# A change to a kernel

A Trainium2 kernel in raw Bass. Each change is traced through the code before it is run; then its result is given, and at the end why.

## The inputs

From the reference program:

~~~python
D_MODEL = 1024
BATCH = 1
SEQ = 256
DEPTH = 2
N_RET_HEADS = 4
RET_HEAD_DIM = 128
RET_WIDTH = N_RET_HEADS * RET_HEAD_DIM
POOL_WINDOWS = (2, 4, 8, 16)
POOL_GROUP_DIM = 128
POOL_WIDTH = len(POOL_WINDOWS) * POOL_GROUP_DIM
MIX_WIDTH = RET_WIDTH + POOL_WIDTH
IN_WIDTH = 4 * RET_WIDTH + POOL_WIDTH
CHUNK = 128
ROPE_BASE = 10000.0
CONV_WIDTH = 31
D_FF = -(-8 * D_MODEL // (3 * 256)) * 256
EPS = 1e-6
N_EVEN = (DEPTH + 1) // 2
N_ODD = DEPTH // 2
N_MIXERS = 2
CONV_WIDTH_2 = 3
HEAD_DIM = 64
N_Q_HEADS = D_MODEL // HEAD_DIM
N_KV_HEADS = 4
GROUP = N_Q_HEADS // N_KV_HEADS
WINDOW = 128
BLOCK = 128
D_FF_2 = ((8 * D_MODEL // 3 + 255) // 256) * 256
QKV_WIDTH = (N_Q_HEADS + 2 * N_KV_HEADS) * HEAD_DIM
N_CONV_LAYERS = (DEPTH + 1) // 2
N_ATTN_LAYERS = DEPTH // 2
_drawn_inputs = setup_inputs
def setup_inputs(seed=0):
    out = dict(first_inputs(seed))
    for name, value in second_inputs(seed + 1).items():
        if name != "x":
            out[name + "_2"] = value
    return out
def setup_inputs(seed=0):
    import zlib
    import numpy as np
    out = dict(_drawn_inputs(seed))
    spreads = {}
    factors = {'conv_b_pw1': 7.315,
     'conv_b_dw': 3.604,
     'conv_ln_b': 7.818,
     'conv_b_pw2': 4.713,
     'attn_q_gain_2': 5.508,
     'attn_k_gain_2': 7.588,
     'attn_sinks_2': 74.83}
    for name, (base, spread) in spreads.items():
        noise = np.random.default_rng([zlib.crc32(name.encode()), seed]).standard_normal(out[name].shape)
        drawn = base * np.exp(spread * noise) if base else spread * noise
        out[name] = __import__('jax').numpy.asarray(drawn.astype(out[name].dtype))
    for name, factor in factors.items():
        out[name] = (out[name] * factor).astype(out[name].dtype)
    return out
~~~

## The kernel

This version passes the check below. Parts that the changes do not touch are left out, as marked.

~~~python
from contextlib import ExitStack
import numpy as np
import concourse.bass as bass
from concourse import mybir
F32 = mybir.dt.float32
F32R = mybir.dt.float32r
I32 = mybir.dt.int32
ALU = mybir.AluOpType
ACT = mybir.ActivationFunctionType
AX = mybir.AxisListType
P = 128
D = 1024
T = 256
KD = D // P
# ... lines 15 to 25 left out
N_RET = 5
# ... lines 27 to 38 left out
C_ID, C_DEC, C_NEG, C_COR, C_MASK = 0, 128, 128 + 1024, 1536, 1600
# ... lines 40 to 49 left out
G_QK, G_V, G_U, G_G, G_MO = 0, 64, 96, 128, 160
# ... lines 51 to 66 left out
def upto(g):
    assert g in MARKS
    return int(MARKED[g])
def stretch(ap, axis, n):
    shape = list(ap.shape)
    shape.insert(axis, n)
    return ap.unsqueeze(axis).broadcast_to(shape)
def halves(ap):
    return ap.rearrange("p (a b) -> p a b", a=2)
# ... lines 76 to 89 left out
RET_ORDER = (4, 5, 6, 7, 0, 1, 2, 3)
LAST_LATE = (0, 1, 2, 3, 4, 5, 6, 8, 9, 10, 11, 12, 13, 14, 7, 15)
# ... lines 92 to 117 left out
    before = {key: order[n - 4] if n >= 4 else (("s", 2, 0), ("x", 0, 0), ("x", 1, 0), ("w", 1, 0))[n]
              for n, key in enumerate(order)}
# ... lines 120 to 130 left out
        self.sem, self.n = sem, 0
# ... lines 132 to 135 left out
def model_kernel(nc, w, poolw, xT, pos, cols, rows, consts, shifts, out):
    ctx = ExitStack()
    with ctx:
        def sb(name, shape, dt=F32):
            return ctx.enter_context(nc.sbuf_tensor(name, shape, dt))
        def sem(name):
            return ctx.enter_context(nc.semaphore(name))
# ... lines 143 to 146 left out
        x2 = sb("x2", [P, KD, 2, T], F32R)
        f2 = sb("f2", [P, KF, 2, T], F32R)
        xh, xl, fh, fl = x2[:, :, 0, :], x2[:, :, 1, :], f2[:, :, 0, :], f2[:, :, 1, :]
# ... lines 150 to 155 left out
        rbc = sb("rbc", [P, T])
# ... lines 157 to 160 left out
        st = sb("st", [P, 6, 2])
# ... lines 162 to 164 left out
        banks = ctx.enter_context(nc.psum_tensor("banks", [P, 8, 512], F32))
        ident = cst[:, C_ID:C_ID + P]
# ... lines 167 to 169 left out
        s_hi, s_lo, s_tiles = sem("hi"), sem("lo"), sem("tiles")
# ... lines 171 to 174 left out
        s_dg, s_spread, s_rbc = sem("dg"), sem("spread"), sem("rbc")
        s_fh, s_fl = sem("fh"), sem("fl")
        dv, pl = Own(sem("dve_own")), Own(sem("pool_own"))
        def colv(name, i):
            return col[:, COLS[name] + i:COLS[name] + i + 1]
        def scratch(off, n):
            return scr[:, off:off + n]
# ... lines 182 to 224 left out
        def early_hi(e, k):
            e.wait_ge(s_first[max(k // 2 + 1, min(k, 1)) if k else 0], 16)
            e.activation(early_half(hi_t, k), early_raw(k), ACT.Copy).then_inc(s_hi if k % 2 else s_hi_half, 1)
        def early_lo(e, k):
            e.wait_ge(s_hi if k % 2 else s_hi_half, k // 2 + 1)
            e.tensor_tensor(early_half(lo_t, k), early_raw(k), early_half(hi_t, k).bitcast(F32),
                            ALU.subtract).then_inc(s_lo if k % 2 else s_lo_half, 1)
        def split_hi(e, p):
            arrived(e, p)
            if p >= RING:
                e.wait_ge(s_tiles, upto(8 * (p - RING) + 7))
            e.activation(hi_t[:, p % RING, :], raw_of(p), ACT.Copy).then_inc(s_hi, 1)
        def split_lo(e, p):
            if p >= RING:
                e.wait_ge(s_tiles, upto(8 * (p - RING) + 7))
            e.wait_ge(s_hi, p + 1)
            e.tensor_tensor(lo_t[:, p % RING, :], raw_of(p), hi_t[:, p % RING, :].bitcast(F32),
                            ALU.subtract).then_inc(s_lo, 1)
# ... lines 243 to 251 left out
        def act_xh(e, i, k):
            if i:
                e.wait_ge(s_h, h_done(i, k))
            e.activation(xh[:, k, :], h[:, k, :], ACT.Copy, scale=gain(i, k)).then_inc(s_xh, 1)
        def dve_xl(e, i, k):
            e.wait_ge(s_xh, x_done(i, k))
            e.scalar_tensor_tensor(xl[:, k, :], h[:, k, :], gain(i, k), xh[:, k, :].bitcast(F32), ALU.mult,
                                   ALU.subtract).then_inc(s_xl, 1)
        def act_square(e, i, k):
            two = i == 4
            for n, (dst, by) in enumerate(((ssum, {}), (ssum2, {"scale": colv("fin_g", k)}))[:1 + two]):
# ... lines 263 to 286 left out
        def tile(e, g, dst, k, parts, first, last, arrives=None):
            slot, r = piece(e, g)
            c = slice(r * P, (r + 1) * P)
            if r == 0:
                e.wait_ge(s_hi, g // 8 + 1)
            if arrives:
                e.wait_ge(*arrives[0])
            e.matmul(dst, hi_t[:, slot, c], parts[:, k, 0, :], start=first, stop=False, skip_group_check=True)
            if arrives:
                e.wait_ge(*arrives[1])
            e.matmul(dst, hi_t[:, slot, c], parts[:, k, 1, :], start=False, stop=False, skip_group_check=True)
            if r == 0:
                e.wait_ge(s_lo, g // 8 + 1)
            m = e.matmul(dst, lo_t[:, slot, c], parts[:, k, 0, :], start=False, stop=last, skip_group_check=True)
            if g in MARKS:
                m.then_inc(s_tiles, 1)
        def broad_run(e, g, to, ks, parts, last_k, arrives=None, order=None, low_to=None, low_first=False):
            n = len(to)
            def high():
                for j in order or range(n):
# ... lines 307 to 312 left out
                    m = e.matmul(halves(banks[:, to[j], :]), hi_t[:, slot, r * P:(r + 1) * P], parts[:, ks[j], :, :],
                                 start=ks[j] == 0 and not low_first, stop=low_first and ks[j] == last_k, skip_group_check=True)
                    if low_first and g + j in MARKS:
                        m.then_inc(s_tiles, 1)
                if low_to is not None:
                    m.then_inc(s_high_sums, 1)
            def low():
                own = low_to is not None
                for j in range(n):
                    slot, r = piece(e, g + j)
                    if r == 0:
                        e.wait_ge(s_lo, (g + j) // 8 + 1)
                    m = e.matmul(banks[:, low_to if own else to[j], 0:T], lo_t[:, slot, r * P:(r + 1) * P], parts[:, ks[j], 0, :],
                                 start=(own or low_first) and ks[j] == 0, stop=not low_first and ks[j] == last_k,
                                 skip_group_check=True)
                    if not low_first and g + j in MARKS:
                        m.then_inc(s_tiles, 1)
            if low_first:
                low()
                high()
            else:
                high()
                low()
        def strip(e, g, dsts, k, first, last, arrives=None):
            slot, r = piece(e, g)
            c = slice(r * P, (r + 4) * P)
            for i in range(2):
                t = slice(i * P, (i + 1) * P)
                if r == 0 and i == 0:
                    e.wait_ge(s_hi, g // 8 + 1)
                if arrives and i == 0:
                    e.wait_ge(*arrives[0])
                e.matmul(dsts[i], xh[:, k, t], hi_t[:, slot, c], start=first, stop=False, skip_group_check=True)
                if arrives and i == 0:
                    e.wait_ge(*arrives[1])
                e.matmul(dsts[i], xl[:, k, t], hi_t[:, slot, c], start=False, stop=False, skip_group_check=True)
                if r == 0 and i == 0:
                    e.wait_ge(s_lo, g // 8 + 1)
                m = e.matmul(dsts[i], xh[:, k, t], lo_t[:, slot, c], start=False, stop=last, skip_group_check=True)
            if g + 3 in MARKS:
                m.then_inc(s_tiles, 1)
        def x_of(i, k):
            return (s_xh, x_done(i, k)), (s_xl, x_done(i, k))
        def f_of(s, n):
            return (s_fh, f_done(s, n)), (s_fl, f_done(s, n))
# ... lines 358 to 366 left out
        def dve_mean(e, i):
            e.wait_ge(s_col_sums, i + 1)
            m = e.tensor_scalar(st[:, 0, :], banks[:, rms_bank(i), 0:2], 1.0 / D, EPS, ALU.mult, ALU.add)
            if i == 4:
                m = e.tensor_scalar(st[:, 2, :], banks[:, rms_bank(i), 2:4], 1.0 / D, None, ALU.mult)
            m.then_inc(s_mean, 1)
        def pool_pow(e, i):
            e.wait_ge(s_mean, i + 1)
            e.tensor_tensor(st[:, 1, :], st[:, 0, :], mh[:, 0:2], ALU.pow).then_inc(s_pow, 1)
        def dve_dg(e, i):
            e.wait_ge(s_pow, i + 1)
            for n in range(4 if i == 4 else 2):
                src = st[:, 3 if i == 4 and n < 2 else 1, n % 2:n % 2 + 1]
                e.tensor_scalar(dg4[:, n, :], ident, src, None, ALU.mult).then_inc(s_dg, 1)
# ... lines 381 to 385 left out
        def dve_rbc(e, i):
            e.wait_ge(s_spread, RBC_AT[i] + 1)
            e.tensor_copy(rbc[:, :], banks[:, rms_bank(i), 0:T]).then_inc(s_rbc, 1)
# ... lines 389 to 391 left out
        t_ring = [scratch(n * 512, 512) for n in range(3)]
        s_ring = [scratch(1536 + n * T, T) for n in range(2)]
        m_ring = [scratch(2048 + n * T, T) for n in range(2)]
        b_ring = [scratch(2560 + n * 512, 512) for n in range(2)]
        def pair_of(u, half):
            return banks[:, PAIRS[u % 3]:PAIRS[u % 3] + 2, half * T:(half + 1) * T]
        def pe_ffn(e, f):
            i, g0, s = 2 * f + 1, G_FFN[f], 2 * f + 1
            both = [PAIRS[v] + t for v in range(WIDE) for t in range(2)]
            for first, n in ((0, 2), (2, 2), (4, 2), (6, 1), (7, 1)):
                broad_run(e, g0 + 4 * first, both * n, [k for k in range(first, first + n) for _ in both], x2, KD - 1,
                          lambda k: x_of(i, k))
            for u in range(WIDE, KF):
# ... lines 405 to 408 left out
                broad_run(e, g0 + 16 * u, [PAIRS[u % 3]] * KD + [PAIRS[u % 3] + 1] * KD, [*range(KD), *range(KD)], x2, KD - 1,
# ... lines 410 to 418 left out
        def dve_ffn(e, f):
# ... lines 420 to 423 left out
            def low(u):
                e.wait_ge(s_fh, f_done(s, u))
                e.tensor_tensor(fl[:, u, :], m_ring[u % 2], fh[:, u, :].bitcast(F32), ALU.subtract).then_inc(s_fl, 1)
            def add(u):
                e.wait_ge(s_side, KF * f + u + 1)
                e.tensor_tensor(halves(t_ring[u % 3]), pair_of(u, 0), halves(b_ring[u % 2]), ALU.add).then_inc(s_up, 1)
# ... lines 430 to 436 left out
            for u in range(KF):
# ... lines 438 to 441 left out
                both = halves(t_ring[u % 3])
                e.wait_ge(s_up, KF * f + u + 1)
                e.tensor_tensor(both, both, stretch(rbc[:, :], 1, 2), ALU.mult).then_inc(s_scaled, 1)
                if u == KF - 1:
# ... lines 446 to 448 left out
                    low(u - 1)
                    low(u)
# ... lines 451 to 453 left out
                if u:
                    gate(u - 1)
                    lo_to(e, c + (11 if u > 1 else 3))
                    low(u - 1)
            for n in range(KD):
# ... lines 459 to 462 left out
                else:
                    e.wait_ge(s_tiles, upto(c - 1))
# ... lines 465 to 468 left out
                if n == KD - 1:
# ... lines 470 to 472 left out
                    e.wait_ge(s_tiles, upto(c - 1))
# ... lines 474 to 482 left out
        def act_ffn(e, f):
            i, g0, s = 2 * f + 1, G_FFN[f], 2 * f + 1
            def high(u):
                e.wait_ge(s_gated, KF * f + u + 1)
                e.activation(fh[:, u, :], m_ring[u % 2], ACT.Copy).then_inc(s_fh, 1)
            def side(u):
                e.wait_ge(s_tiles, upto(g0 + 16 * max(u, 1) + 15))
                if u >= 2:
                    e.wait_ge(s_up, KF * f + u - 1)
                e.activation(halves(b_ring[u % 2]), pair_of(u, 1), ACT.Copy).then_inc(s_side, 1)
# ... lines 493 to 495 left out
            for u in range(KF):
# ... lines 497 to 505 left out
                e.activation(s_ring[u % 2], t_ring[u % 3][:, 0:T], ACT.Silu).then_inc(s_silu, 1)
# ... lines 507 to 528 left out
        def pe_out_blocks(e, s, g0, n_outer, order, first, last):
            for b in range(first, last):
                pe_out_block(e, s, g0, n_outer, order, b % 8, b // 8)
# ... lines 532 to 535 left out
        def dve_out(e, s, g0, n_outer, bias=None):
# ... lines 537 to 541 left out
            for pair in range(4):
                c = g0 + 8 * n_outer + (8 - n_outer) * (2 * pair + 2)
                lo_to(e, c)
                e.wait_ge(s_tiles, upto(c - 1))
                ps = banks[:, OUT_BANKS[pair], :]
                if bias is None:
                    both = h[:, 2 * pair:2 * pair + 2, :]
                    e.tensor_tensor(both, halves(ps), both, ALU.add).then_inc(s_h, 1)
                else:
                    for j in (2 * pair, 2 * pair + 1):
                        e.scalar_tensor_tensor(h[:, j, :], ps[:, (j % 2) * T:(j % 2 + 1) * T], colv(bias, j), h[:, j, :],
# ... lines 553 to 570 left out
        def act_start(e):
            e.dma_start(col[:, 0:FIRST_COLS], cols[:, 0:FIRST_COLS]).then_inc(s_col0, 16)
            e.wait_ge(s_one, 1)
            e.activation(st[:, 5, 0:1], one[:, 0:1], ACT.Copy)
# ... lines 575 to 585 left out
        def dve_start(e):
# ... lines 587 to 595 left out
            n = dv.mark(e.tensor_scalar(w1, w0, colv("inv", 0), None, ALU.mult))
# ... lines 597 to 599 left out
            n = dv.mark(e.tensor_scalar(kk, kk, MAGIC, None, ALU.subtract))
# ... lines 601 to 613 left out
            e.tensor_scalar(w0, w0, PI_IN, -PI_IN, ALU.min, ALU.max).then_inc(s_angle, 1)
        def pool_start(e):
            for k in range(KD):
                if k % 2 == 0:
                    e.wait_ge(s_x[k // 2], 16)
                if k == 0:
                    pl.mark(e.tensor_tensor(ssum[:, :], h[:, 0, :], h[:, 0, :], ALU.mult))
                    continue
                m = pl.mark(e.tensor_tensor(sq[:, k % 2, :], h[:, k, :], h[:, k, :], ALU.mult))
                e.wait_ge(pl.sem, m)
                if k > 1:
                    e.wait_ge(s_ssum, k - 1)
                e.tensor_tensor(ssum[:, :], ssum[:, :], sq[:, k % 2, :], ALU.add).then_inc(s_ssum, 1)
        UPW = 16 + T
# ... lines 628 to 634 stand in the diff
        tb = [scratch(R0 + 1024 + n * 512, 512) for n in range(2)]
        R1 = R0 + 2048
# ... lines 637 to 652 stand in the diff
            half, at = k % 2, k // 2 + 1
            dsts = [banks[:, v, t * T:(t + 1) * T] for v in range(2) for t in range(2)]
            cols_of = [slice((4 * half + j) * P, (4 * half + j + 1) * P) for j in range(4)]
            e.wait_ge(s_hi if half else s_hi_half, at)
            e.wait_ge(s_xh, x_done(0, k))
            for j in range(4):
                e.matmul(dsts[j], hi_t[:, k // 2, cols_of[j]], x2[:, k, 0, :], start=k == 0 and j % 2 == 0, stop=False,
                         skip_group_check=True)
            e.wait_ge(s_xl, x_done(0, k))
            for j in range(4):
                e.matmul(dsts[j], hi_t[:, k // 2, cols_of[j]], x2[:, k, 1, :], start=False, stop=False,
                         skip_group_check=True)
            e.wait_ge(s_lo if half else s_lo_half, at)
            for j in range(4):
                m = e.matmul(dsts[j], lo_t[:, k // 2, cols_of[j]], x2[:, k, 0, :], start=False, stop=k == KD - 1,
                             skip_group_check=True)
            if half:
                m.then_inc(s_tiles, 1)
        def pe_retention(e):
            for k in range(KD):
                pe_first_tiles(e, k)
            for u in range(2, 4):
                for t in range(2):
                    for k in range(KD):
                        c = 16 * u + 8 * t + k
                        if c == 48:
                            pe_col_sums(e, 0)
                        if c == 60:
                            pe_spread(e, 0)
                        tile(e, G_QK + c, banks[:, u, t * T:(t + 1) * T], k, x2, k == 0, k == KD - 1)
            for k in range(KD):
                strip(e, G_V + 4 * k, (banks[:, 4, :], banks[:, 5, :]), k, k == 0, k == KD - 1)
            for u in range(2):
                e.wait_ge(s_qk, u + 1)
# ... lines 687 to 702 stand in the diff
            m.then_inc(s_pv, 1)
            for hd in range(4):
                c = slice(hd * P, (hd + 1) * P)
# ... lines 706 to 718 stand in the diff
            pe_out_blocks(e, 0, G_MO, N_RET, RET_ORDER, 20, 40)
            pe_out_rest(e, 0, G_MO, N_RET, RET_ORDER)
        def pe_pool(e, half):
            ps = banks[:, half, :]
            e.wait_ge(s_pw, 16)
            e.wait_ge(s_u, half + 1)
            e.wait_ge(s_y, 2 * half + 2)
            for a in range(2):
                gi = 2 * half + a
                m = plain(e, ps[:, a * T:(a + 1) * T], pw[:, gi, :], y_ap[gi])
            m.then_inc(s_pp, 1)
        def pe_head_scores(e, hd):
            ps = banks[:, 4 + hd, :]
            e.wait_ge(s_qk, 3 + hd // 2)
            if hd == 0:
                e.wait_ge(s_v, 2)
            plain(e, ps[:, 0:T], qk[:, 4 + hd, 0:P], qk[:, hd, :])
            plain(e, ps[:, T:T + P], qk[:, 4 + hd, P:T], qk[:, hd, P:T]).then_inc(s_scores, 1)
        def act_retention(e):
            hi_to(e, 35)
            e.wait_ge(s_angle, 2)
            e.activation(sin, w1, ACT.Sin, scale=colv("sgn", 0))
            e.activation(cos, w0, ACT.Sin).then_inc(s_sines, 1)
            for u, c in zip(range(4), (51, 59, 67, 75)):
                hi_to(e, c)
                ps = banks[:, u, :]
                e.wait_ge(s_tiles, upto(16 * max(u, 1) + 15))
                if u >= 2:
# ... lines 747 to 755 stand in the diff
                for a in range(2):
# ... lines 757 to 773 stand in the diff
            e.wait_ge(s_cst, 16)
            dve_dg(e, 0)
            lo_to(e, 60)
            dve_rbc(e, 0)
            e.wait_ge(s_sines, 1)
            e.tensor_tensor(cosr, cos, rbc[:, :], ALU.mult)
            tables = dv.mark(e.tensor_tensor(sinr, sin, rbc[:, :], ALU.mult))
            for u, c in zip(range(4), (63, 67, 71, 75)):
                lo_to(e, c)
                ps = banks[:, u, :]
                e.wait_ge(s_swap, u + 1)
                if u == 0:
                    e.wait_ge(dv.sem, tables)
                e.tensor_tensor(halves(ta[u % 2]), halves(ps), stretch(cosr, 1, 2), ALU.mult)
                n = dv.mark(e.tensor_tensor(halves(tb[u % 2]), halves(tb[u % 2]), stretch(sinr, 1, 2), ALU.mult))
                e.wait_ge(dv.sem, n)
                e.tensor_tensor(qk[:, 2 * u:2 * u + 2, :], halves(ta[u % 2]), halves(tb[u % 2]), ALU.add).then_inc(s_qk, 1)
            lo_to(e, 96)
            e.wait_ge(s_tiles, upto(G_V + 31))
            for a in range(2):
                m = vm[:, 4 * a:4 * a + 4]
                n = dv.mark(e.tensor_reduce(m, by_head(banks[:, 4 + a, :]), AX.X, ALU.add))
                e.wait_ge(dv.sem, n)
                n = dv.mark(e.tensor_scalar(m, m, st[:, 1, a:a + 1], 1.0 / P, ALU.mult, ALU.mult))
                e.wait_ge(dv.sem, n)
                e.scalar_tensor_tensor(by_head(vt[:, a, :]), by_head(banks[:, 4 + a, :]), st[:, 1, a:a + 1],
                                       stretch(m, 2, P), ALU.mult, ALU.subtract).then_inc(s_v, 1)
            for u in range(2):
                c = G_U + 16 * (u + 1)
                lo_to(e, c)
                e.wait_ge(s_tiles, upto(c - 1))
                e.tensor_tensor(up[:, 2 * u:2 * u + 2, 16:UPW], halves(banks[:, u, :]), stretch(rbc[:, :], 1, 2),
                                ALU.mult).then_inc(s_u, 1)
            e.wait_ge(s_qk, 4)
            for gi in range(4):
                e.wait_ge(s_win, gi + 1)
                e.scalar_tensor_tensor(y_ap[gi], wide[(0, 0, 1, 1)[gi]][:, 16:UPW], 1.0 / (2 << gi), up[:, gi, 16:UPW],
                                       ALU.mult, ALU.subtract).then_inc(s_y, 1)
            e.wait_ge(s_y, 4)
            def masked(hd):
                e.wait_ge(s_scores, hd + 1)
                ps = banks[:, 4 + hd, :]
                dec = cst[:, C_DEC + T * hd:C_DEC + T * hd + T]
                e.tensor_tensor(sT[:, hd, 0:T], ps[:, 0:T], dec, ALU.mult)
                e.tensor_tensor(sT[:, hd, T:T + P], ps[:, T:T + P], dec[:, 0:P], ALU.mult).then_inc(s_sT, 1)
            def pooled_low(half):
                e.wait_ge(s_fh, f_done(0, 2 * half + 1))
                for a in range(2):
# ... lines 822 to 841 stand in the diff
                e.wait_ge(s_osq, a + 1)
                n = dv.mark(e.tensor_reduce(gst[:, 4 * a:4 * a + 4], by_head(osq[a]), AX.X, ALU.add))
            e.wait_ge(dv.sem, n)
# ... lines 845 to 865 stand in the diff
            pool_pow(e, 0)
            read = {0: 0, 1: 0}
            at = 0
            e.wait_ge(s_cst, 16)
            for gi in range(4):
                e.wait_ge(s_u, gi // 2 + 1)
                cur = up[:, gi, :]
                for s in range(gi + 1):
                    sh = 1 << s
                    low = 2 * sh - 1
                    dst = wide[at % 2]
                    if read[at % 2]:
                        e.wait_ge(s_y, read[at % 2])
                    e.wait_ge(pl.sem, pl.n)
                    pl.mark(e.tensor_tensor(dst[:, low:UPW], cur[:, low:UPW], cur[:, low - sh:UPW - sh], ALU.add))
# ... lines 881 to 887 left out
            e.wait_ge(s_gmean, 1)
            e.tensor_tensor(gst[:, 8:16], gst[:, 0:8], mh[:, 0:8], ALU.pow).then_inc(s_gpow, 1)
        US_C, SW, NU = 288, 284, 3
        u_r = [scratch(n * US_C, US_C) for n in range(NU)]
        C0 = NU * US_C
        ct_r = [scratch(C0 + n * 512, 512) for n in range(2)]
        cs_r = [scratch(C0 + 1024 + n * T, T) for n in range(2)]
        C1 = C0 + 1024 + 2 * T
        dw = scratch(C1, 8 * T).rearrange("p (a b) -> p a b", a=8)
        C2 = C1 + 8 * T
        NQ = 4
        dsq = scratch(C2, NQ * T).rearrange("p (a b) -> p a b", a=NQ)
        sum_q = scratch(C2 + NQ * T, T)
        C3 = C2 + (NQ + 1) * T
        NS = 3
        stack = [scratch(C3 + n * 4 * SW, 4 * SW).rearrange("p (a b) -> p a b", a=4) for n in range(NS)]
        C4 = C3 + NS * 4 * SW
        diags = [scratch(C4 + n * PIECE, PIECE).rearrange("p (a b c) -> p a b c", a=4, b=8) for n in range(NS)]
# ... lines 906 to 917 left out
        def c_pair(u, half):
            return banks[:, CPAIRS[u % 3]:CPAIRS[u % 3] + 2, half * T:(half + 1) * T]
# ... lines 920 to 939 left out
        def pe_conformer(e):
            for u in range(KD):
# ... lines 942 to 947 left out
                broad_run(e, G_PW1 + 16 * u, [CPAIRS[u % 3]] * KD + [CPAIRS[u % 3] + 1] * KD, [*range(KD), *range(KD)], x2, KD - 1,
# ... lines 949 to 976 left out
            pe_out_blocks(e, 2, G_PW2, N_CONF, range(KD), 0, 8 * N_CONF)
# ... lines 978 to 995 left out
        def act_conformer(e):
# ... lines 997 to 1004 left out
            for u in range(KD):
                c = G_PW1 + 16 * (u + 1)
                hi_to(e, c)
                e.wait_ge(s_tiles, upto(c - 1))
                if u:
                    e.wait_ge(s_cup, u)
                e.activation(halves(cb), c_pair(u, 1), ACT.Copy).then_inc(s_cside, 1)
                if u < KD - 1:
                    hi_to(e, c + 3)
                for v in ((), (0, 1))[u == 1] if u < 2 else (u,):
# ... lines 1015 to 1017 left out
                    e.activation(cs_r[v % 2], ct_r[v % 2][:, T:2 * T], ACT.Sigmoid,
                                 bias=colv("b_pw1", 8 + v)).then_inc(s_sig, 1)
# ... lines 1020 to 1028 left out
            e.activation(cs_r[0][:, 0:1], cs_r[0][:, 0:1], ACT.Silu)
            e.wait_ge(s_cstat, 1)
            for j in range(KD):
# ... lines 1032 to 1034 left out
                if j >= NQ:
                    e.wait_ge(s_fl, f_done(2, j - NQ))
                e.activation(dsq[:, j % NQ, :], dw[:, j, :], ACT.Silu, scale=colv("ln_g", j),
                             bias=colv("ln_b", j)).then_inc(s_cz, 1)
                e.wait_ge(s_cz, j + 1)
                e.activation(fh[:, j, :], dsq[:, j % NQ, :], ACT.Copy).then_inc(s_fh, 1)
        def dve_conformer(e):
            def add(u):
# ... lines 1043 to 1045 left out
                e.tensor_tensor(halves(ct_r[u % 2]), c_pair(u, 0), halves(cb), ALU.add).then_inc(s_cup, 1)
            def scale(u):
                both = halves(ct_r[u % 2])
                e.wait_ge(s_cup, u + 1)
                if u < KD - 1:
                    e.tensor_tensor(both, both, stretch(rbc[:, :], 1, 2), ALU.mult).then_inc(s_cscaled, 1)
                    return
                e.tensor_tensor(both[:, 1, :], both[:, 1, :], rbc[:, :], ALU.mult).then_inc(s_cscaled, 1)
                n = dv.mark(e.tensor_tensor(both[:, 0, :], both[:, 0, :], rbc[:, :], ALU.mult))
                e.wait_ge(dv.sem, n)
            def glu(u):
# ... lines 1057 to 1061 left out
                e.scalar_tensor_tensor(u_r[u % NU][:, 30:30 + T], ct_r[u % 2][:, 0:T], colv("b_pw1", u), cs_r[u % 2],
                                       ALU.add, ALU.mult).then_inc(s_cu, 1)
            def diagonals(u):
# ... lines 1065 to 1067 left out
                e.tensor_tensor(diags[u % NS].rearrange("p a b c -> p (a b) c"), stretch(mask, 1, 32), stretch(by_tap, 2, 32),
                                ALU.mult).then_inc(s_diag, 1)
            def take(u):
                ps = banks[:, CONV_BANKS[u % 2], 0:T]
                e.wait_ge(s_conv, u + 1)
                if u < 2:
                    e.tensor_scalar(dw[:, u, :], ps, colv("b_dw", u), None, ALU.add).then_inc(s_dw, 1)
                else:
                    e.scalar_tensor_tensor(dw[:, u, :], ps, colv("b_dw", u), shift, ALU.add, ALU.subtract).then_inc(s_dw, 1)
# ... lines 1077 to 1091 left out
            scale(0)
            scale(1)
# ... lines 1094 to 1096 left out
            for u in range(2, KD):
# ... lines 1098 to 1100 left out
                scale(u)
# ... lines 1102 to 1111 left out
                if u == 5:
# ... lines 1113 to 1115 left out
                    e.tensor_tensor(dw[:, 0:2, :], dw[:, 0:2, :], stretch(shift, 1, 2), ALU.subtract).then_inc(s_cen, 1)
# ... lines 1117 to 1138 left out
            n = dv.mark(e.tensor_scalar(st[:, 2:4, :], ps[:, 0:4].rearrange("p (a b) -> p a b", a=2), 1.0 / D, None, ALU.mult))
            e.wait_ge(dv.sem, n)
            n = dv.mark(e.tensor_tensor(st[:, 4, :], st[:, 2, :], st[:, 2, :], ALU.mult))
            e.wait_ge(dv.sem, n)
            e.scalar_tensor_tensor(st[:, 0, :], st[:, 3, :], EPS, st[:, 4, :], ALU.add, ALU.subtract).then_inc(s_cmean, 1)
            for a in range(2):
                m = e.tensor_scalar(dg4[:, a, :], ident, st[:, 2, a:a + 1], None, ALU.mult)
            m.then_inc(s_cdg, 1)
            e.wait_ge(s_cpow, 1)
            for a in range(2):
                m = e.tensor_scalar(dg4[:, 2 + a, :], ident, st[:, 1, a:a + 1], None, ALU.mult)
            m.then_inc(s_cdg, 1)
            for j in range(KD):
# ... lines 1152 to 1154 left out
                n = dv.mark(e.tensor_tensor(dw[:, j, :], dw[:, j, :], banks[:, NORM_BANKS[0], 0:T], ALU.subtract))
# ... lines 1156 to 1158 left out
                if j:
                    low(e, j - 1)
            low(e, KD - 1)
        def low(e, j):
            e.wait_ge(s_fh, f_done(2, j))
            e.tensor_tensor(fl[:, j, :], dsq[:, j % NQ, :], fh[:, j, :].bitcast(F32), ALU.subtract).then_inc(s_fl, 1)
        def pool_conformer(e):
            e.wait_ge(s_fl, f_done(1, KF - 1))
# ... lines 1167 to 1169 left out
            e.tensor_tensor(st[:, 1, :], st[:, 0, :], mh[:, 0:2], ALU.pow).then_inc(s_cpow, 1)
        US = 8 + T
        su_r = [scratch(n * US, US) for n in range(2)]
        S0 = 2 * US
        sb_r = [scratch(S0 + n * T, T) for n in range(2)]
        sc_r = [scratch(S0 + 2 * T + n * T, T) for n in range(2)]
        sy_r = [scratch(S0 + 4 * T + n * T, T) for n in range(2)]
        r1b = scratch(SCR - T, T)
        s_spad, s_sc1, s_su, s_stap, s_sy, s_sgate, s_res = (
            sem("spad"), sem("sc1"), sem("su"), sem("stap"), sem("sy"), sem("sgate"), sem("res"))
        def pe_short(e):
            for u in range(16):
# ... lines 1182 to 1185 left out
                for t in range(2 - u % 2):
                    for k in range(KD):
                        half, of = divmod(LAST_LATE[8 * t + k], KD) if u == 0 else (t, k)
                        c = 24 * j + 16 * (u % 2) + 8 * half + of
# ... lines 1190 to 1193 left out
                        tile(e, G_CI + c, banks[:, SHORT_BANKS[u % n_banks], half * T:(half + 1) * T], of, x2,
                             of == 0 and (u > 0 or half == 0), of == KD - 1, x_of(4, of) if u == 0 else None)
            e.wait_ge(s_su, KD)
            e.wait_ge(s_sc1, KD)
            pe_out_blocks(e, 4, G_CO, N_SHORT, range(KD), 0, 8 * N_SHORT)
# ... lines 1199 to 1204 left out
        def act_short(e):
            for u in range(16):
                j = u // 2
                hi_to(e, short_c(u))
                if u % 2 == 0:
# ... lines 1210 to 1212 left out
                    e.activation(sy_r[j % 2], su_r[j % 2][:, 6:6 + T], ACT.Copy, scale=colv("w_c3", j)).then_inc(s_stap, 1)
                else:
                    hi_to(e, short_c(u) + 3)
                    e.wait_ge(s_sgate, j + 1)
                    e.activation(fh[:, j, :], sc_r[j % 2], ACT.Copy).then_inc(s_fh, 1)
        def dve_short(e):
# ... lines 1219 to 1224 left out
            n = dv.mark(e.tensor_copy(rbc[:, :], banks[:, RMS_BANK, T:2 * T]))
            e.wait_ge(dv.sem, n)
            e.tensor_tensor(rb2[:, :], rbc[:, :], rbc[:, :], ALU.mult).then_inc(s_rbc, 1)
            e.wait_ge(s_rbc, RBC_AT[4] + 1)
            for u in range(16):
# ... lines 1230 to 1233 left out
                e.wait_ge(s_tiles, upto(G_CI + 24 * j + (15, 23)[u % 2]))
                if u % 2 == 0:
# ... lines 1236 to 1243 left out
                    n = dv.mark(e.scalar_tensor_tensor(y, ub[:, 7:7 + T], colv("w_c3", 8 + j), y, ALU.mult, ALU.add))
                    e.wait_ge(dv.sem, n)
                    e.scalar_tensor_tensor(y, ub[:, 8:8 + T], colv("w_c3", 16 + j), y, ALU.mult, ALU.add).then_inc(s_sy, 1)
                else:
                    e.tensor_tensor(sc_r[j % 2], ps[:, 0:T], rbc[:, :], ALU.mult).then_inc(s_sc1, 1)
# ... lines 1249 to 1253 left out
                    e.wait_ge(s_fh, f_done(4, j))
                    e.tensor_tensor(fl[:, j, :], sc_r[j % 2], fh[:, j, :].bitcast(F32), ALU.subtract).then_inc(s_fl, 1)
                    e.scalar_tensor_tensor(h[:, j, :], h[:, j, :], colv("fin_g", j), r1b, ALU.mult, ALU.mult).then_inc(s_res, 1)
            e.wait_ge(s_res, KD)
        def pool_short(e):
            e.wait_ge(s_fl, f_done(3, KF - 1))
# ... lines 1260 to 1262 left out
            n = pl.mark(e.tensor_tensor(st[:, 3, :], st[:, 0, :], mh[:, 0:2], ALU.pow))
# ... lines 1264 to 1272 left out
            e.tensor_tensor(st[:, 1, :], st[:, 3, :], st[:, 5, :], ALU.mult).then_inc(s_pow, 1)
# ... lines 1274 to 1285 left out
        qg = scratch(A2 + 24, 1)
        roots = [scratch(A2 + 32 + 32 * n, 32) for n in range(3)]
        sqb = [scratch(A2 + 128 + 512 * n, 512) for n in range(2)]
# ... lines 1289 to 1298 left out
        def att_bank(e, *key):
            before = ATT_BEFORE[key]
            if before is not None:
# ... lines 1302 to 1306 left out
                elif what == "v":
                    e.wait_ge(s_fl, f_done(6, p))
# ... lines 1309 to 1319 left out
        def pe_project(e, g0, dst, i, middle=None):
            for k in range(KD):
                if middle and k in middle:
                    middle[k]()
                strip(e, g0 + 4 * k, dst, k, k == 0, k == KD - 1, x_of(i, k) if g0 == G_S1 else None)
        def pe_q_transposes(e, t):
            e.wait_ge(s_qn, (2, 4, 4, 6)[t])
            ps = att_bank(e, "t", t, 0)
            for g in range(2):
                for a in range(2):
                    tt = 2 * t + g
                    src = qn[:, a, tt * P:(tt + 1) * P] if tt < 6 else qv[:, a, (tt - 6) * P:(tt - 5) * P]
                    m = e.transpose(ps[:, (2 * g + a) * P:(2 * g + a + 1) * P], src, ident)
            m.then_inc(s_tq, 1)
        def pe_k_transposes(e):
            e.wait_ge(s_kd, 4)
            for half in range(2):
                ps = banks[:, 4 + half, :]
                for g in range(2):
                    for a in range(2):
                        n = 2 * half + g
                        m = e.transpose(ps[:, (2 * g + a) * P:(2 * g + a + 1) * P], kd[:, a, n * P:(n + 1) * P], ident)
                m.then_inc(s_tk, 1)
        def pe_att_scores(e, p):
# ... lines 1344 to 1347 left out
            for part in range(2):
                for odd in range(2):
                    r = slice(64 * odd, 64 * odd + 64)
# ... lines 1351 to 1355 left out
        def pe_weigh(e, p):
            e.wait_ge(s_div, p + 1)
            for odd in range(2):
                ps = att_bank(e, "w", p, odd)
                for part in range(3):
                    m = e.transpose(ps[:, part * P:(part + 1) * P], sc[p % 3][:, odd, 1 + part * P:1 + (part + 1) * P], ident)
# ... lines 1362 to 1375 left out
        def pe_attention(e):
# ... lines 1377 to 1391 left out
            for p in range(1, 8):
# ... lines 1393 to 1396 left out
                pe_out_blocks(e, 6, G_WO, N_ATT, range(KD), 7 * (p - 1), 7 * (p - 1) + 4)
# ... lines 1398 to 1400 left out
                pe_out_blocks(e, 6, G_WO, N_ATT, range(KD), 7 * (p - 1) + 4, min(7 * p, 8 * N_ATT))
            pe_out_rest(e, 6, G_WO, N_ATT, range(KD))
        def act_q_copy(e, t):
            e.wait_ge(s_tq, t + 1)
            e.activation(qT[:, 2 * t:2 * t + 2, :], halves(banks[:, ATT_BANK["t", t, 0], :]), ACT.Copy,
                         scale=qg).then_inc(s_qT, 1)
# ... lines 1407 to 1414 left out
        def act_weights(e, p):
            for odd in range(2):
# ... lines 1417 to 1419 left out
                e.activation(pT[p % 2][:, odd, :], banks[:, ATT_BANK["w", p, odd], 0:384], ACT.Copy).then_inc(s_pT, 1)
        def act_values(e, p):
            e.wait_ge(s_val, p + 1)
            e.activation(fh[:, p, :], banks[:, ATT_BANK["v", p, 0], 0:T], ACT.Copy).then_inc(s_fh, 1)
        def act_attention(e):
            def strip_squares(c, bs):
                e.wait_ge(s_tiles, upto((G_S1, G_S2)[c] + 31))
                for a in range(2):
                    if c:
                        e.wait_ge(s_nms, 2 * c + a - 1)
                    e.activation(sqb[a], banks[:, bs[a], :], ACT.Square, scale=st[:, 1, a:a + 1]).then_inc(s_nsq, 1)
# ... lines 1431 to 1434 left out
            for half in range(2):
                e.wait_ge(s_tk, half + 1)
                e.activation(kT[:, 2 * half:2 * half + 2, :], halves(banks[:, 4 + half, :]), ACT.Copy,
                             scale=colv("k_g", 0)).then_inc(s_kT, 1)
# ... lines 1439 to 1450 left out
            e.wait_ge(s_tiles, upto(G_S3 + 31))
            e.activation(qv[:, 0, 256:512], banks[:, 0, 256:512], ACT.Copy, scale=st[:, 1, 0:1]).then_inc(s_vv[0], 1)
            e.activation(qv[:, 0, 0:256], banks[:, 0, 0:256], ACT.Copy, scale=st[:, 1, 0:1]).then_inc(s_qv[0], 1)
# ... lines 1454 to 1476 left out
        def dve_attention(e):
# ... lines 1478 to 1483 left out
            def normed(c, a, dst, src, first, width):
                r = roots[c][:, 16 * a + 8 + first:16 * a + 8 + first + width]
                return e.scalar_tensor_tensor(dst, heads(src), st[:, 1, a:a + 1], stretch(r, 2, 64), ALU.mult, ALU.mult)
# ... lines 1487 to 1492 left out
            e.wait_ge(s_fl, f_done(5, KF - 1))
            e.tensor_scalar(qg, colv("q_g", 0), 0.125, None, ALU.mult).then_inc(s_qg, 1)
# ... lines 1495 to 1516 left out
            e.wait_ge(s_tiles, upto(G_S3 + 31))
            e.tensor_scalar(qv[:, 1, 256:512], banks[:, 1, 256:512], st[:, 1, 1:2], None, ALU.mult).then_inc(s_vv[1], 1)
            e.tensor_scalar(qv[:, 1, 0:256], banks[:, 1, 0:256], st[:, 1, 1:2], None, ALU.mult).then_inc(s_qv[1], 1)
# ... lines 1520 to 1527 left out
            for p in range(2, 8):
# ... lines 1529 to 1534 left out
                if p == 2:
                    for a in range(2):
                        src = heads(qv[:, a, 0:256])
                        e.wait_ge(s_npow, 5 + a)
                        e.tensor_tensor(src, src, stretch(roots[2][:, 16 * a + 8:16 * a + 12], 2, 64),
# ... lines 1540 to 1566 left out
        def dve_values(e, p):
            e.wait_ge(s_fh, f_done(6, p))
            e.tensor_tensor(fl[:, p, :], banks[:, ATT_BANK["v", p, 0], 0:T], fh[:, p, :].bitcast(F32),
                            ALU.subtract).then_inc(s_fl, 1)
        def pool_attention(e):
            def sinks(p):
# ... lines 1573 to 1576 left out
                e.tensor_copy(sc[p % 3][:, :, 0:386:385], stretch(row[:, 2 * p:2 * p + 2], 2, 2)).then_inc(s_sink, 1)
# ... lines 1578 to 1615 left out
        def _(e):
            act_start(e)
            act_retention(e)
            act_out(e, 0, G_MO, N_RET)
# ... lines 1620 to 1630 left out
        def _(e):
            dve_start(e)
            dve_retention(e)
            dve_out(e, 0, G_MO, N_RET)
# ... lines 1635 to 1655 left out
def kernel(**inputs):
# ... lines 1657 to 1661 left out
    def tiles(w):
        k, n = w.shape
        return w.reshape(k // 128, 128, n // 128, 128).transpose(1, 2, 0, 3)
    def strips(w):
        k, n = w.shape
        return w.reshape(k // 128, 128, n // 512, 512).transpose(1, 2, 0, 3)
    def flat(t):
        return t.reshape(128, -1)
    def wide(t, n):
        return _np.concatenate([flat(t[:, 0:n].transpose(0, 2, 1, 3)), flat(t[:, n:])], axis=1)
    def outer(w, order, n):
        t = tiles(w)[:, :, list(order), :]
        return _np.concatenate([flat(t[:, :, 0:n].transpose(0, 2, 1, 3)), flat(t[:, :, n:])], axis=1)
    def mixed(*parts):
        t = _np.stack(parts, axis=2)
        return t.reshape(128, -1, *t.shape[3:])
    w_in = a["ret_w_in"][0]
    c_in = a["conv_w_in_2"][0]
    qkv = a["attn_w_qkv_2"][0]
    pw1 = a["conv_w_pw1"][0]
    gu2 = a["ffn_w_gate_up_2"]
# ... lines 1683 to 1689 stand in the diff
    parts += [flat(mixed(tiles(c_in[:, 0:1024]), tiles(c_in[:, 2048:3072]), tiles(c_in[:, 1024:2048]))),
              outer(a["conv_w_out_2"][0], range(8), N_SHORT)]
    parts += ffn(gu2[0][:, 0:2816], gu2[0][:, 2816:], a["ffn_w_down_2"][0])
    parts += [*[flat(strips(t)) for t in (_np.concatenate([qkv[:, 1024:1280], qkv[:, 0:256]], axis=1), qkv[:, 256:768],
              _np.concatenate([qkv[:, 768:1024], qkv[:, 1280:1536]], axis=1))], outer(a["attn_w_o_2"][0], range(8), N_ATT)]
    parts += ffn(gu2[1][:, 0:2816], gu2[1][:, 2816:], a["ffn_w_down_2"][1])
    w = _np.concatenate(parts, axis=1)
    w = _np.ascontiguousarray(w.reshape(128, -1, CHUNK).transpose(1, 0, 2))
    def column(v):
        return _np.asarray(v).reshape(-1, 128).T
    taps = _np.concatenate([a["conv_w_dw"][0], _np.zeros((1, 1024), _np.float32)])
    taps = taps.reshape(8, 4, 8, 4, 32).transpose(1, 4, 2, 3, 0).reshape(128, 256)
    f = _np.float32(10000.0) ** (-_np.arange(64, dtype=_np.float32) / _np.float32(64))
# ... lines 1703 to 1718 left out
    for hd in range(4):
        lg = _np.log1p(-(2.0 ** (-5.0 - hd)))
        c[:, C_DEC + 256 * hd:C_DEC + 256 * hd + 256] = _np.where(
# ... lines 1722 to 1739 left out
~~~

## The check

Each version is built for the chip and then run in the instruction-level simulator with its race detector on. The run must end, and the outputs must be finite and agree with the reference within bounds. A version can fail by a data race, a semaphore race, a deadlock, NaN or inf, wrong values, a read of memory that it has not written, or a refusal by the build. The simulator fills memory that was never written with NaN and refuses most reads of bytes that still belong to an earlier tile. The race detector takes semaphore waits and drains, with what follows from them, as order. Queue order serves between TensorE's matmuls and transposes, except in the row-tile case below; on another engine it does not order a compute instruction's write after an earlier compute instruction's read, whatever the distance. It also counts as data races, when nothing orders them, two engines on one PSUM bank and 32-partition quadrant, reads included; two matmuls from different row tiles of one tiling mode into one bank and quadrant; and two Pool instructions in which different Q7 cores both read or both write the same 16 partitions, the cores being counted from each operand's start partition. A wait on an engine's compute instruction covers its earlier compute instructions. Most reads of SBUF or PSUM bytes last written under another tensor's name are refused, padding included.

## Change 1, to the kernel above

~~~diff
--- before.py
+++ after.py
@@ -628,7 +628,7 @@
         cosr, sinr = scratch(4 * T, T), scratch(5 * T, T)
         qk = scratch(6 * T, 8 * T).rearrange("p (a b) -> p a b", a=8)
         vt = scratch(14 * T, 4 * T).rearrange("p (a b) -> p a b", a=2)
-        gs = scratch(18 * T, 4 * T).rearrange("p (a b) -> p a b", a=4)
+        gs = scratch(18 * T, 4 * T).rearrange("p (a b) -> p a b", a=2)
         up = scratch(22 * T, 4 * UPW).rearrange("p (a b) -> p a b", a=4)
         R0 = 22 * T + 4 * UPW
         ta = [scratch(R0 + n * 512, 512) for n in range(2)]
@@ -637,16 +637,15 @@
         sT = scratch(R1, 4 * 384).rearrange("p (a b) -> p a b", a=4)
         wide = [scratch(R1, UPW), scratch(R1 + UPW, UPW)]
         y_ap = [cos, sin, cosr, sinr]
-        oT = qk[:, 0:4, :]
         on = qk[:, 4:8, :].rearrange("p (a c) b -> p a (c b)", a=2)
         osq = tb
         vm = scratch(2 * T, 8)
         gst = up[:, 0, 0:16]
         assert R1 + 4 * 384 <= SCR
         s_swap, s_qk, s_v, s_u, s_win, s_y = sem("swap"), sem("qk"), sem("v"), sem("u"), sem("win"), sem("y")
-        s_scores, s_sT, s_g, s_gs, s_pv, s_pp = sem("scores"), sem("sT"), sem("g"), sem("gs"), sem("pv"), sem("pp")
-        s_osq, s_gmean, s_gpow, s_on, s_turned, s_o = (
-            sem("osq"), sem("gmean"), sem("gpow"), sem("on"), sem("turned"), sem("o"))
+        s_scores, s_sT, s_gs, s_pv, s_pp = sem("scores"), sem("sT"), sem("gs"), sem("pv"), sem("pp")
+        s_osq, s_gmean, s_gpow, s_on, s_turned = (
+            sem("osq"), sem("gmean"), sem("gpow"), sem("on"), sem("turned"))
         def by_head(ap):
             return ap.rearrange("p (a b) -> p a b", b=P)
         def pe_first_tiles(e, k):
@@ -687,16 +686,13 @@
                 for t in range(2):
                     for k in range(KD):
                         tile(e, G_U + 16 * u + 8 * t + k, banks[:, u, t * T:(t + 1) * T], k, x2, k == 0, k == KD - 1)
-            for u in range(2):
-                e.wait_ge(s_qk, u + 3)
-                for t in range(2):
-                    for k in range(KD):
-                        c = 16 * u + 8 * t + k
-                        tile(e, G_G + c, banks[:, 2 + u, t * T:(t + 1) * T], k, x2, k == 0, k == KD - 1)
-                        if c % 8 == 3:
-                            pe_head_scores(e, c // 8)
-                        if c in (12, 24):
-                            pe_pool(e, c // 24)
+            e.wait_ge(s_qk, 4)
+            for k in range(KD):
+                strip(e, G_G + 4 * k, (banks[:, 2, :], banks[:, 3, :]), k, k == 0, k == KD - 1)
+                if k % 2 == 0:
+                    pe_head_scores(e, k // 2)
+                if k in (3, 5):
+                    pe_pool(e, k // 5)
             for hd in range(4):
                 e.wait_ge(s_sT, max(hd + 1, 3))
                 m = plain(e, banks[:, 6, hd * P:(hd + 1) * P], sT[:, hd, 0:P], vt[:, 0, hd * P:(hd + 1) * P])
@@ -706,13 +702,15 @@
                 plain(e, banks[:, 7, c], sT[:, hd, P:T], vt[:, 0, c], True, False)
                 m = plain(e, banks[:, 7, c], sT[:, hd, T:T + P], vt[:, 1, c], False, True)
             m.then_inc(s_pv, 1)
-            e.wait_ge(s_g, 2)
-            pe_out_blocks(e, 0, G_MO, N_RET, RET_ORDER, 0, 20)
+            e.wait_ge(s_gs, 1)
+            pe_out_blocks(e, 0, G_MO, N_RET, RET_ORDER, 0, 2)
+            e.wait_ge(s_gs, 2)
+            pe_out_blocks(e, 0, G_MO, N_RET, RET_ORDER, 2, 20)
             for pr in range(2):
                 e.wait_ge(s_fl, f_done(0, 2 * pr + 1))
                 for hd in (2 * pr, 2 * pr + 1):
                     for a in range(2):
-                        e.wait_ge(s_on, a + 1)
+                        e.wait_ge(s_on, 2 * hd + a + 1)
                         m = e.transpose(banks[:, pr, (2 * (hd % 2) + a) * P:(2 * (hd % 2) + a + 1) * P],
                                         on[:, a, hd * P:(hd + 1) * P], ident)
                 m.then_inc(s_turned, 1)
@@ -747,9 +745,6 @@
                     e.wait_ge(s_qk, u - 1)
                 e.activation(tb[u % 2][0:64], ps[64:128], ACT.Copy)
                 e.activation(tb[u % 2][64:128], ps[0:64], ACT.Copy).then_inc(s_swap, 1)
-            def gates(u):
-                e.wait_ge(s_g, u + 1)
-                e.activation(gs[:, 2 * u:2 * u + 2, :], halves(ta[u]), ACT.Silu).then_inc(s_gs, 1)
             for half in range(2):
                 hi_to(e, G_G + 12 + 12 * half)
                 e.wait_ge(s_pp, half + 1)
@@ -757,17 +752,18 @@
                     gi = 2 * half + a
                     e.activation(fh[:, 4 + gi, :], banks[:, half, a * T:(a + 1) * T], ACT.Copy,
                                  scale=colv("pool_s", gi)).then_inc(s_fh, 1)
-                if half == 0:
-                    gates(0)
             hi_to(e, G_G + 32)
+            e.wait_ge(s_tiles, upto(G_G + 31))
+            for a in range(2):
+                e.activation(gs[:, a, :], banks[:, 2 + a, :], ACT.Silu, scale=st[:, 1, a:a + 1]).then_inc(s_gs, 1)
             for a in range(2):
                 e.wait_ge(s_pv, a + 1)
                 e.activation(osq[a], banks[:, 6 + a, :], ACT.Square).then_inc(s_osq, 1)
-            gates(1)
             hi_to(e, G_MO + 28)
             for hd in range(4):
-                e.wait_ge(s_o, hd + 1)
-                e.activation(fh[:, hd, :], oT[:, hd, :], ACT.Copy).then_inc(s_fh, 1)
+                e.wait_ge(s_turned, hd // 2 + 1)
+                e.activation(fh[:, hd, :], banks[:, hd // 2, (hd % 2) * T:(hd % 2 + 1) * T], ACT.Copy,
+                             scale=colv("ret_g", hd)).then_inc(s_fh, 1)
         def dve_retention(e):
             lo_to(e, 48)
             dve_mean(e, 0)
@@ -822,20 +818,14 @@
                     gi = 2 * half + a
                     e.scalar_tensor_tensor(fl[:, 4 + gi, :], banks[:, half, a * T:(a + 1) * T], colv("pool_s", gi),
                                            fh[:, 4 + gi, :].bitcast(F32), ALU.mult, ALU.subtract).then_inc(s_fl, 1)
-            def gates(u):
-                e.wait_ge(s_tiles, upto(G_G + 16 * u + 15))
-                e.tensor_tensor(halves(ta[u]), halves(banks[:, 2 + u, :]), stretch(rbc[:, :], 1, 2),
-                                ALU.mult).then_inc(s_g, 1)
             lo_to(e, G_G + 4)
             masked(0)
             lo_to(e, G_G + 12)
             masked(1)
             pooled_low(0)
-            gates(0)
             lo_to(e, G_G + 20)
             masked(2)
             masked(3)
-            gates(1)
             lo_to(e, G_G + 28)
             pooled_low(1)
             for a in range(2):
@@ -845,21 +835,17 @@
             e.tensor_scalar(gst[:, 0:8], gst[:, 0:8], 1.0 / P, EPS, ALU.mult, ALU.add).then_inc(s_gmean, 1)
             lo_to(e, G_MO + 4)
             e.wait_ge(s_gpow, 1)
-            for a in range(2):
-                e.tensor_tensor(by_head(on[:, a, :]), by_head(banks[:, 6 + a, :]), stretch(gst[:, 8 + 4 * a:12 + 4 * a], 2, P),
-                                ALU.mult).then_inc(s_on, 1)
+            for hd in range(4):
+                c = slice(hd * P, (hd + 1) * P)
+                for a in range(2):
+                    e.wait_ge(s_gs, a + 1)
+                    e.scalar_tensor_tensor(on[:, a, c], banks[:, 6 + a, c], gst[:, 8 + 4 * a + hd:9 + 4 * a + hd], gs[:, a, c],
+                                           ALU.mult, ALU.mult).then_inc(s_on, 1)
             lo_to(e, G_MO + 20)
-            def low(hd):
+            for hd in range(4):
                 e.wait_ge(s_fh, f_done(0, 4 + hd))
-                e.tensor_tensor(fl[:, hd, :], oT[:, hd, :], fh[:, hd, :].bitcast(F32), ALU.subtract).then_inc(s_fl, 1)
-            for hd in range(4):
-                e.wait_ge(s_turned, hd // 2 + 1)
-                e.wait_ge(s_gs, hd // 2 + 1)
-                e.scalar_tensor_tensor(oT[:, hd, :], banks[:, hd // 2, (hd % 2) * T:(hd % 2 + 1) * T], colv("ret_g", hd),
-                                       gs[:, hd, :], ALU.mult, ALU.mult).then_inc(s_o, 1)
-                if hd:
-                    low(hd - 1)
-            low(3)
+                e.scalar_tensor_tensor(fl[:, hd, :], banks[:, hd // 2, (hd % 2) * T:(hd % 2 + 1) * T], colv("ret_g", hd),
+                                       fh[:, hd, :].bitcast(F32), ALU.mult, ALU.subtract).then_inc(s_fl, 1)
             lo_to(e, G_MO + 32)
         def pool_retention(e):
             pl.mark(e.memset(up[:, :, 0:16], 0.0))
@@ -1683,7 +1669,7 @@
     def ffn(gate, up, down):
         return [wide(mixed(tiles(gate), tiles(up)), 2 * WIDE), flat(tiles(down))]
     parts = [wide(tiles(w_in[:, 0:1024]), 4), flat(strips(w_in[:, 1024:1536])), flat(tiles(w_in[:, 2048:2560])),
-             flat(tiles(w_in[:, 1536:2048])), outer(a["mix_w_out"][0], (4, 5, 6, 7, 0, 1, 2, 3), N_RET)]
+             flat(strips(w_in[:, 1536:2048])), outer(a["mix_w_out"][0], (4, 5, 6, 7, 0, 1, 2, 3), N_RET)]
     parts += ffn(a["ffn_w_gate"][0], a["ffn_w_up"][0], a["ffn_w_down"][0])
     parts += [flat(mixed(tiles(pw1[:, 0:1024]), tiles(pw1[:, 1024:2048]))), outer(a["conv_w_pw2"][0], range(8), N_CONF)]
     parts += ffn(a["ffn_w_gate"][1], a["ffn_w_up"][1], a["ffn_w_down"][1])
~~~

### Trace

1. The hunks in order.
- `gs` becomes [P, 2, 512], token-major, on the same bytes.
- `oT`, `s_g` and `s_o` are removed.
- The PE gate projection becomes `strip` into banks 2 and 3, with `pe_head_scores` at k = 0, 2, 4, 6 and `pe_pool` at k = 3, 5.
- `pe_out_blocks` 0..2 stand behind `s_gs` 1, and 2..20 behind `s_gs` 2; the transposes wait on `s_on` at `2 * hd + a + 1`.
- ACT `gates` is removed.
- ACT runs Silu from banks 2, 3 into `gs`, and copies `fh[:, hd]` from banks 0, 1 behind `s_turned`.
- DVE `gates` is removed.
- DVE writes `on` in eight pieces including `gs`, and `fl[:, hd]` from banks 0, 1.
- The host lays the gate weights out as `strips`.

2. Values. `strip` computes `xh[:, k, t]` transposed times four weight tiles, so bank 2 + a holds tokens a·128.. by 512 gate columns. `strips` gives 8 k-blocks of 512 columns, 32 tiles; g = 128 + 4k gives r = 0 or 4, as for `G_V`. The rms factor per token is `st[:, 1, a:a + 1]`, the scale that `vt` uses in this layout. `on[:, a, c]` is bank 6 + a times `gst[:, 8 + 4a + hd]` times `gs[:, a, c]`, all token-major, with one PSUM input. `ret_g` is applied per partition after the transpose. The product is the old one.

3. `s_tiles` count. `strip` increments only when `g + 3 in MARKS`: 131, 135, ..., 159. The old loop incremented at any marked g in 128..159. Printed waits use 8n + 7 (`split_hi`) and 143, 159 (old `gates`), all of the form 4k + 3. `MARKS` itself is left out. The printed marks keep their count.

4. Banks 2, 3 before the strip. Their readers are the ACT swap copies and the DVE `ta` product for u = 2, 3. `e.wait_ge(s_qk, 4)` follows both, since the fourth `qk` add comes after `s_swap` 4. `rms_bank(0)` is left out; `dve_rbc` precedes the `qk` adds on DVE and is covered too.

5. Do the moved PE waits deadlock? k = 0: `pe_head_scores(0)` needs `s_qk` 3 and `s_v` 2, behind tiles up to 95 only. k = 3: `pe_pool(0)` needs `s_u` 1 and `s_y` 2; DVE reaches them after `lo_to(e, 128)` and tile 127. k = 5: `5 // 5 = 1`, needing `s_u` 2 and `s_y` 4, same place. The strip at k = 2, 4, 6 needs pieces 17, 18, 19. ACT's `hi_to(G_G + 24)` follows `s_pp` 1 (k = 3) and `hi_to(G_G + 32)` follows `s_pp` 2 (k = 5). DVE's `lo_to(G_G + 20)` follows `pooled_low(0)` and `masked(1)` (k = 2), while `lo_to(G_G + 28)` follows `masked(3)`, whose scores come after strip k = 6, which itself needs piece 19. If `lo_to(c)` only reached piece c // 8, piece 19 would come at `G_G + 28` = 156, after `masked(3)`, and a cycle would form. The body of `lo_to` is left out. The passing code constrains it: there head 3's scores came at c = 27, after tile 152 (piece 19), with the same DVE order `masked(3)` then `lo_to(G_G + 28)`. So piece 19 is supplied by `lo_to(G_G + 20)` at the latest. Likewise old `pe_pool(1)` at c = 24 came after tile 152, so piece 19's high half came by `hi_to(G_G + 24)` at the latest. For piece 18: old `pe_pool(0)` and scores 1 came before tile 144, as they do now. No cycle follows from the printed lines.

6. Silu operands. ACT waits `upto(G_G + 31)` for banks 2, 3. Who orders the read of `st[:, 1]`, written by `pool_pow(e, 0)`? Chain: `s_pow`, `dve_dg`, the `qk` adds, `s_qk` 4, PE, `s_tiles`. The next writer is `pool_pow(e, 1)`, behind `s_mean` 2, which needs the out projection that waits on `s_gs` 2. Both sides are ordered. The `gs` bytes have the same writer engine as before.

7. Reuse of banks 2, 3 by `pe_out_blocks`. Blocks 0, 1 run after `s_gs` 1, while the second Silu may still read bank 3. `OUT_BANKS` and `pe_out_block` are left out; `dve_out` shows two columns j per bank, so blocks 0, 1 write one bank. Which one cannot be read from the printed lines.

8. `on` and the transposes. DVE increments `s_on` in order hd, a, giving 2·hd + a + 1: 1, 2 for hd 0 and 7, 8 for hd 3, as PE waits. `on` overlays `qk[:, 4:8]`, last read by the score matmuls, which precede `s_pv`, `s_osq`, `s_gpow`. DVE's reads of banks 6, 7 follow ACT's squares through `s_osq`. Transposes into bank pr wait on `s_fl` at `f_done(0, 2 * pr + 1)`, the pooled readers. Removed waits: `s_turned` on DVE is now carried by `s_fh`. `f_done(0, 4 + hd)` matches four pooled increments followed by four more.

9. The new readers of banks 0, 1. Formerly only DVE read them after the transposes. Now ACT reads `banks[:, hd // 2, (hd % 2) * T:...]` and DVE reads the same expression, all 128 partitions.
- ACT hd 0: waits `s_turned` 1, reads bank 0 columns 0:256, increments `s_fh`.
- ACT hd 1: waits `s_turned` 1, already met, reads bank 0 columns 256:512.
- DVE hd 0: waits `s_fh` at `f_done(0, 4)`, the ACT hd 0 copy only, and reads bank 0 columns 0:256.
Is DVE hd 0 ordered against ACT hd 1? DVE waits for the first copy alone, and the ACT loop holds no wait on `s_fl`. The two instructions are released by the same event. The Trainium skill, "PSUM — Partial Sum Buffer", states that two engines on one bank and quadrant collide even when both read and the columns are disjoint, and the check counts this as a data race. The contrast is `pooled_low`, whose `f_done(0, 2 * half + 1)` waits for both copies of a bank before reading. The pair repeats in bank 1: DVE hd 2 waits on `f_done(0, 6)` while ACT hd 3 reads columns 256:512. `lo_to(e, G_MO + 20)` precedes the loop and waits on `s_hi` from splits issued before these copies, so it adds no order. The conflict stands.

10. Later writes of banks 0, 1 lie in `pe_out_blocks` 20..40 and `pe_out_rest`, which come after step 9.

11. Weighing. Layout, operands, counts and space give no refusal, and step 5 finds no cycle. Step 7 rests on unseen lines and would be a data race as well. Step 9 is unordered on every schedule: ScalarE's copy for hd 1 and VectorE's `fl[:, 0, :]` both read bank 0. The version is expected to fail by a PSUM bank conflict reported as a data race.

Verdict before the run: it fails with a data race (chance of passing: 4 in 100).

### Result

The version failed with a data race.

~~~text
PsumBankConflict: PSUM bank conflict (core 0): DVE READ(banks) and the earlier Activation READ(banks) both use PSUM bank 0, partitions 0-31, and nothing orders them: the earlier instruction is Activation instruction #62 and engine DVE is only synchronized with Activation instructions through #61.
Prior Instruction I-964 : ACT Activation wait:S[turned]>=1 out=[dt.float32r@f2_set+512:[[11264, 128], [1, 256]]] in=[dt.float32@banks_set+256:[[4096, 128], [1, 256]], 0, dt.float32@col_set+43:[[412, 128], [1, 1]], 0] func=ActivationFunctionType.Copy  update:S[fh]++1
Current Instruction I-3419 : DVE TensorScalarPtr wait:S[fh]>=5 out=[dt.float32r@f2_set+256:[[11264, 128], [1, 256]]] in=[dt.float32@banks_set:[[4096, 128], [1, 256]], dt.float32@col_set+42:[[412, 128], [1, 1]], dt.float32@f2_set:[[11264, 128], [1, 256]]] op0=AluOpType.mult reverse0=False op1=AluOpType.subtract reverse1=False apply_transpose=False is_tensor_scalar_addr=False is_scalar_tensor_tensor=True is_tensor_tensor_scan=False negate_second_output=False  update:S[fl]++1
~~~

## Trying a fix

Step 9 found this fault. The earlier Activation read at `banks_set+256` is its hd 1 copy (`turned>=1`, instruction #62); the DVE read is `fl[:, 0, :]`. Its `fh>=5` is `f_done(0, 4)`, covering Activation only through #61. The repair waits for both copies of each bank.

~~~diff
--- before.py
+++ after.py
@@ -844,5 +844,5 @@
             lo_to(e, G_MO + 20)
             for hd in range(4):
-                e.wait_ge(s_fh, f_done(0, 4 + hd))
+                e.wait_ge(s_fh, f_done(0, 5 + hd // 2 * 2))
                 e.scalar_tensor_tensor(fl[:, hd, :], banks[:, hd // 2, (hd % 2) * T:(hd % 2 + 1) * T], colv("ret_g", hd),
                                        fh[:, hd, :].bitcast(F32), ALU.mult, ALU.subtract).then_inc(s_fl, 1)
~~~

DVE now waits for six `s_fh` increments before heads 0 and 1 and for eight before heads 2 and 3, so each bank's two ACT reads are finished first. The ACT loop waits only on `s_turned`, and the transposes need only the pooled `s_fl`, so no cycle arises. Head 2's DVE read is cured too. What remains is the left-out bank reuse of step 7 and the later blocks, a modest risk. Chance of passing: 88 in 100.

The patched version passed the check.

The run confirms that waiting for both ScalarE copies of a bank removes the reported conflict; the patched version was not run on a chip. The patch cures the fault and keeps the whole change, giving up only the overlap of VectorE's hd 0 and hd 2 reads with ScalarE's next copy from the same bank. The forecast's "the transposes need only the pooled `s_fl`" is false: they also wait on `s_on` at `2 * hd + a + 1`.

## Why change 1 failed

The deciding rule is in the Trainium skill, "PSUM — Partial Sum Buffer": two engines on one bank and quadrant collide, two reads of disjoint columns included. The page reports an error status and mostly wrong read data, so on a chip the results would be at risk whenever the reads overlap (not run). Before the change ScalarE copied from `oT` in SBUF, leaving VectorE the only reader of the transposes.

The trace in hindsight. Step 9 decided it and named the reported pair. The message confirms step 8's count for `f_done(0, 4)`.

Step 10 is wrong in placing later writes of banks 0 and 1 in blocks 20 to 40 and the rest. `b % 8` takes blocks 0 to 19 through all eight output columns, so every output bank already holds partial sums when the transposes overwrite banks 0 and 1 in between. The output banks therefore cannot include those two.

Steps 3, 4, 5 and 7 rested on left-out lines (`MARKS`, `rms_bank`, `lo_to`, `OUT_BANKS`, `pe_out_block`); step 5 inferred `lo_to` from the passing order. The patched version keeps the strip loop, the `s_gs` waits and the later blocks, so its simulator pass removes these doubts for the checker. The second pair, hd 2 against hd 3 in bank 1, was not reported; in the patched version VectorE's hd 2 read waits at `f_done(0, 7)`, which covers both copies of that bank.

To carry over. When a change makes ScalarE and VectorE both read one PSUM bank slice by slice, check that each VectorE read is ordered, before or after, against every ScalarE read of the same bank and 32-partition quadrant, not only the read of its own slice. Reads that nothing orders must lie in different banks or different quadrants.
